# A change to a kernel

A Trainium2 kernel in Tile. Each change is traced through the code before it is run; then its result is given, and at the end why.

## The inputs

From the reference program:

~~~python
D_MODEL = 1024
BATCH = 1
SEQ = 1024
DEPTH = 2
N_A = DEPTH // 2
N_B = DEPTH - N_A
N_VRES = max(N_A - 1, 0)
HEAD_DIM = 64
N_HEADS = D_MODEL // HEAD_DIM
D_FF = 4 * D_MODEL
DECAY_LORA = 64
AAA_LORA = 64
MV_LORA = 32
GATE_LORA = 160
Q_BLOCK = 128
N_MOD = 6
NORM_EPS = 1e-6
GN_EPS = 64e-5
L2_EPS = 1e-12
kernel_name = 'yoco_rwkv7_fox_hybrid'
_drawn_inputs = setup_inputs
def setup_inputs(seed: int = 0) -> dict:
    key = jax.random.key(seed)
    keys = iter(jax.random.split(key, 48))
    f32 = jnp.float32
    def nrm(shape, scale):
        return jax.random.normal(next(keys), shape, f32) * scale
    def unif(shape, lo, hi):
        return jax.random.uniform(next(keys), shape, f32, lo, hi)
    D = D_MODEL
    return {
        'x': nrm((BATCH, SEQ, D), 1.0),
        'c': nrm((BATCH, D), 1.0),
        'mod_w': nrm((DEPTH, D, N_MOD * D), 0.2 * D ** -0.5),
        'mod_b': nrm((DEPTH, N_MOD * D), 0.01),
        'norm_mix_g': 1.0 + nrm((DEPTH, D), 0.02),
        'norm_mlp_g': 1.0 + nrm((DEPTH, D), 0.02),
        'mlp_up': nrm((DEPTH, D, D_FF), D ** -0.5),
        'mlp_down': nrm((DEPTH, D_FF, D), D_FF ** -0.5),
        'rw_mu': unif((N_A, 6, D), 0.0, 1.0),
        'rw_wr': nrm((N_A, D, D), D ** -0.5),
        'rw_wk': nrm((N_A, D, D), D ** -0.5),
        'rw_wv': nrm((N_A, D, D), D ** -0.5),
        'rw_wo': nrm((N_A, D, D), D ** -0.5),
        'rw_w0': unif((N_A, D), -6.0, 0.0),
        'rw_w1': nrm((N_A, D, DECAY_LORA), D ** -0.5),
        'rw_w2': nrm((N_A, DECAY_LORA, D), 0.1 * DECAY_LORA ** -0.5),
        'rw_a0': nrm((N_A, D), 0.1),
        'rw_a1': nrm((N_A, D, AAA_LORA), D ** -0.5),
        'rw_a2': nrm((N_A, AAA_LORA, D), 0.1 * AAA_LORA ** -0.5),
        'rw_g1': nrm((N_A, D, GATE_LORA), D ** -0.5),
        'rw_g2': nrm((N_A, GATE_LORA, D), GATE_LORA ** -0.5),
        'rw_kk': 0.85 + nrm((N_A, D), 0.02),
        'rw_ka': 1.0 + nrm((N_A, D), 0.02),
        'rw_rk': nrm((N_A, N_HEADS, HEAD_DIM), 0.1),
        'rw_lnw': 1.0 + nrm((N_A, D), 0.02),
        'rw_lnb': nrm((N_A, D), 0.01),
        'rw_v0': 1.0 + nrm((N_VRES, D), 0.02),
        'rw_v1': nrm((N_VRES, D, MV_LORA), D ** -0.5),
        'rw_v2': nrm((N_VRES, MV_LORA, D), 0.1 * MV_LORA ** -0.5),
        'kv_norm_g': 1.0 + nrm((D,), 0.02),
        'kv_mod_w': nrm((D, 2 * D), 0.2 * D ** -0.5),
        'kv_mod_b': nrm((2 * D,), 0.01),
        'kv_w': nrm((D, 2 * D + N_HEADS), D ** -0.5),
        'kv_fb': unif((N_HEADS,), 1.0, 5.0),
        'kv_kg': 1.0 + nrm((HEAD_DIM,), 0.02),
        'fx_wqg': nrm((N_B, D, 2 * D), D ** -0.5),
        'fx_qg': 1.0 + nrm((N_B, HEAD_DIM), 0.02),
        'fx_wo': nrm((N_B, D, D), D ** -0.5),
        'final_g': 1.0 + nrm((D,), 0.02),
    }
def setup_inputs(seed=0):
    import zlib
    import numpy as np
    out = dict(_drawn_inputs(seed))
    spreads = {}
    factors = {'norm_mix_g': 2.76,
     'rw_w1': 8.0,
     'rw_w2': 8.0,
     'rw_kk': 4.916,
     'rw_ka': 4.842,
     'rw_lnw': 5.403,
     'rw_lnb': 24.213,
     'kv_norm_g': 8.0,
     'kv_mod_b': 8.0,
     'kv_kg': 8.0,
     'fx_qg': 8.0,
     'final_g': 23.912,
     'norm_mlp_g': 3.259}
    for name, (base, spread) in spreads.items():
        noise = np.random.default_rng([zlib.crc32(name.encode()), seed]).standard_normal(out[name].shape)
        drawn = base * np.exp(spread * noise) if base else spread * noise
        out[name] = __import__('jax').numpy.asarray(drawn.astype(out[name].dtype))
    for name, factor in factors.items():
        out[name] = (out[name] * factor).astype(out[name].dtype)
    return out
~~~

## The kernel

This version passes the check below. Parts that the changes do not touch are left out, as marked.

~~~python
from contextlib import ExitStack
import concourse.bass as bass
import concourse.tile as tile
from concourse import mybir
F32 = mybir.dt.float32
F32R = mybir.dt.float32r
BF16 = mybir.dt.bfloat16
AF = mybir.ActivationFunctionType
ALU = mybir.AluOpType
AX = mybir.AxisListType
PSUM = bass.MemoryType.PSUM
T = 1024
HT = 512
D = 1024
KT = 8
NH = 16
HD = 64
# ... lines 18 to 57 left out
class K:
# ... lines 59 to 64 left out
    def col(self, name, i=0, n=1):
        o = PC[name] + i
        return self.prm[:, o:o + n]
# ... lines 68 to 70 left out
    def t(self):
        return self.tp.tile([128, HT], F32, name="t", tag="t")
# ... lines 73 to 76 left out
    def small(self):
        p, tag, n = self.smalls[self.nsmall % len(self.smalls)]
        self.nsmall += 1
        return p.tile([128, HT], F32, name=tag, tag=tag, bufs=n)
# ... lines 81 to 86 left out
        nc.scalar.copy(out=wh, in_=raw)
# ... lines 88 to 97 left out
    def drain(self, g):
        for _ in g:
            pass
    def beside(self, g, other, n):
        due = 0.0
        while True:
            try:
                next(g)
            except StopIteration as e:
                return e.value
            due += n
            self.take(other, int(due))
            due -= int(due)
    def take(self, g, n):
        for _ in range(n):
            next(g, None)
    def proj(self, hs, src, mts, evac, lead=1):
        mts = list(mts)
        for g in [mts[:lead]] + [[m] for m in mts[lead:]]:
            w = [self.load_w(src(m)) for m in g]
            ps = [[self.bank() for _ in hs] for _ in g]
            for js in ([[j] for j in range(len(hs))] if len(g) > 1 else [range(len(hs))]):
                for k in range(KT):
                    for i in range(len(g)):
                        self.mm3([ps[i][j] for j in js], w[i][0][:, k], w[i][1][:, k], [hs[j] for j in js], k, k == 0, k == KT - 1)
                        yield
            for i, m in enumerate(g):
                for p, h in zip(ps[i], hs):
                    evac(m, h[0], p)
    def split(self, out_h, out_l, src, eng=None):
        self.nc.scalar.copy(out=out_h, in_=src)
# ... lines 129 to 143 left out
        ps = self.small()
# ... lines 145 to 147 left out
    def layer_mod(self, l, j, pool=False):
        o = l * 48 + j * 8
        self.mod(self.ap["modw"][l], j * D, PC[f"modb{l}"] + j * 8, self.md[:, o:o + 8], pool)
    def mdc(self, l, j):
        return self.md[:, l * 48 + j * 8:l * 48 + j * 8 + 8]
    def gains(self, g, sc, out):
        self.nc.vector.scalar_tensor_tensor(out=out, in0=sc, scalar=1.0, in1=g, op0=ALU.add, op1=ALU.mult)
# ... lines 155 to 159 left out
    def rms(self, x, out, direct=False):
        self.drain(self.rms_g(x, out, direct))
    def rms_g(self, x, out, direct=False):
        nc = self.nc
        ps = self.small()
        for k in range(KT):
# ... lines 166 to 169 left out
            else:
                nc.gpsimd.tensor_tensor(out=acc, in0=acc, in1=sq, op=ALU.add)
# ... lines 172 to 174 left out
        nc.scalar.activation(out=out, in_=ps, func=AF.Ln, bias=self.eps)
        nc.scalar.activation(out=out, in_=out, func=AF.Exp, scale=-0.5)
        self.newton(ps, self.eps, out, self.t())
    def normed(self, x, rs, A, sh, hh, hl):
        nc = self.nc
        for k in range(KT):
            t = self.t()
            nc.vector.scalar_tensor_tensor(out=t, in0=x[k], scalar=A[:, k:k + 1], in1=rs, op0=ALU.mult, op1=ALU.mult)
            nc.scalar.activation(out=hh[k], in_=t, func=AF.Identity, bias=sh[:, k:k + 1])
            nc.vector.scalar_tensor_tensor(out=hl[k], in0=t, scalar=sh[:, k:k + 1], in1=hh[k].bitcast(F32), op0=ALU.add, op1=ALU.subtract)
    def pool(self, es, name, bufs=1, side="left", space=None):
        kw = dict(space=space) if space else {}
        return es.enter_context(self.tc.tile_pool(name=name, bufs=bufs, side=side, **kw))
    def run(self, stop=99):
        tc, nc, ap = self.tc, self.nc, self.ap
        V, S = nc.vector, nc.scalar
        with ExitStack() as es:
            cp = self.cp = self.pool(es, "const")
# ... lines 193 to 198 left out
            self.gneps = cp.tile([128, 1], F32, name="gneps")
            V.memset(self.gneps, GN_EPS)
            self.ones_d = cp.tile([128, 128], F32, name="ones_d")
            V.memset(self.ones_d, 1.0 / D)
            self.blk_m = cp.tile([128, 128], F32, name="blk_m")
            V.tensor_scalar(out=self.blk_m, in0=self.cst("blk"), scalar1=1.0 / HD, scalar2=None, op0=ALU.mult)
# ... lines 205 to 209 left out
            S.activation(out=self.cact, in_=self.col("c", 0, 8), func=AF.Tanh, scale=0.5)
            V.tensor_scalar(out=self.cact, in0=self.cact, scalar1=0.5, scalar2=0.5, op0=ALU.mult, op1=ALU.add)
            V.tensor_tensor(out=self.cact, in0=self.cact, in1=self.col("c", 0, 8), op=ALU.mult)
            self.a0h = cp.tile([128, 8], F32, name="a0h")
            V.tensor_scalar(out=self.a0h, in0=self.col("a0", 0, 8), scalar1=0.5, scalar2=None, op0=ALU.mult)
            self.kah = cp.tile([128, 8], F32, name="kah")
            V.tensor_scalar(out=self.kah, in0=self.col("ka", 0, 8), scalar1=0.5, scalar2=None, op0=ALU.mult)
            self.ka1 = cp.tile([128, 8], F32, name="ka1")
            V.tensor_scalar(out=self.ka1, in0=self.col("ka", 0, 8), scalar1=-0.5, scalar2=1.0, op0=ALU.mult, op1=ALU.add)
            self.qg8 = cp.tile([128, 1], F32, name="qg8")
            V.tensor_scalar(out=self.qg8, in0=self.col("qg"), scalar1=-HD ** -0.5, scalar2=None, op0=ALU.mult)
            self.md = cp.tile([128, 112], F32, name="md")
            self.A = cp.tile([128, 40], F32, name="A")
            self.G = cp.tile([128, 32], F32, name="G")
            dr = es.enter_context(tc.tile_pool(name="dram", bufs=1, space=bass.MemoryType.DRAM))
            dt = lambda n, s, d=F32: dr.tile(s, d, name=n)
            for n in ("Rd", "kkd", "kpd", "bd", "VTd", "bvd", "yd", "Gd", "od"):
                setattr(self, n, dt(n, [KT, 128, T]))
            self.Vd = dt("Vd", [T, D])
            self.Qd = [dt(n, [KT, 128, T]) for n in ("Qhd", "Qld")]
            self.K2d = [dt(n, [KT, 128, T]) for n in ("Khd", "Kld")]
            self.V2d = dt("V2d", [NH, 128, 8, 128])
            self.rd = dt("rd", [NH, T])
# ... lines 233 to 239 stand in the diff
            pg = self.pool(es, "pg", space=PSUM)
            self.banks, self.nbank = [(pg, "pj", 2)], 0
# ... lines 242 to 269 stand in the diff
            self.smalls = [(pg, "pms", 1), (px, "pmt", 1)]
            x[1] = self.load_x(self.pool(es, "x1"), 1)
            eh = es.enter_context(ExitStack())
# ... lines 273 to 283 stand in the diff
                    self.layer_mod(1, j)
                    self.take(m1, 40)
                for j in range(2):
                    self.mod(ap["kvmodw"], j * D, PC["kvmodb"] + j * 8, self.md[:, 96 + j * 8:104 + j * 8])
                    self.take(m1, 40)
                for o, j in ((16, 2), (24, 5)):
                    V.tensor_scalar(out=self.G[:, o:o + 8], in0=self.mdc(1, j), scalar1=1.0, scalar2=None, op0=ALU.add)
                self.gains(self.col("nmix1", 0, 8), self.mdc(1, 1), self.A[:, 16:24])
                self.gains(self.col("nmlp1", 0, 8), self.mdc(1, 4), self.A[:, 24:32])
                self.gains(self.col("kvg", 0, 8), self.md[:, 104:112], self.A[:, 32:40])
                self.take(m1, 100)
                rs = self.rs = [xq.tile([128, HT], F32, name=f"rs{j}") for j in range(2)]
                self.rms(x[0], rs[0])
                kv = self.norm_half(x, 0, rs[0], self.A[:, 32:40], self.md[:, 96:104], hp)
                self.drain(m1)
            eg.close()
            for n in self.dbg:
                self.tap(n, getattr(self, n))
            if self.tap_x(x, stop, 3):
                ed.close()
                return
            e3 = es.enter_context(ExitStack())
            hp2 = self.pool(e3, "hp2", 8, side="right")
            q0 = []
            self.phase_kv(x, rs, kv, hp1, lambda: q0.append(self.norm_half(x, 0, rs[0], self.A[:, 16:24], self.mdc(1, 0), hp2)))
            eh.close()
            ex.close()
            if stop <= 4:
                return
            self.phase_fox(x, rs, q0[0], hp, pg)
            e3.close()
            self.phase_out(x, hp, pg, es)
    def norm_half(self, x, j, rs, A, sh, hp):
        hh = [hp.tile([128, HT], F32R, name="hh", tag="hh") for k in range(KT)]
# ... lines 318 to 326 stand in the diff
            for j in range(2):
                for k in range(KT):
                    self.nc.sync.dma_start(out=self.ap["out"][k][:, j * HT:(j + 1) * HT], in_=x[j][k])
        return stop == at
    def load_x(self, pool, j):
        x = [pool.tile([128, HT], F32, name=f"x{j}{k}") for k in range(KT)]
# ... lines 333 to 404 stand in the diff
        w1, a1, g1 = lw
        ps = self.bank()
        for k in range(KT):
            xx = self.shift(h[j][k])
            for w, i, o in ((w1, 1, 0), (a1, 4, 64)):
                nc.tensor.matmul(out=ps[o:o + 64], lhsT=w[:, k], rhs=self.mix(h[j][k], xx, i, k), start=k == 0, stop=k == KT - 1)
                yield
        S.activation(out=self.zt[0:64, s], in_=ps[0:64], func=AF.Tanh)
        S.copy(out=al[:, s], in_=ps[64:128])
# ... lines 414 to 427 stand in the diff
        ident = self.cst("ident")
        j = half
        s = slice(j * HT, (j + 1) * HT)
        def e(n, b=2):
            return ev.tile([128, HT], F32, name=n, tag=n, bufs=b)
        def evac_v(m, j, ps):
            v = e("e0")
            S.copy(out=v, in_=ps)
            nc.sync.dma_start(out=self.VTd[m][:, s], in_=v)
            pt = self.small()
            for i in range(4):
                PE.transpose(out=pt[:, i * 128:(i + 1) * 128], in_=v[:, i * 128:(i + 1) * 128], identity=ident)
            ptv = pt.rearrange("p (g c) -> p g c", c=HD)
            mean = ev.tile([128, 8], F32, name="vm", tag="vm")
            V.tensor_reduce(out=mean, in_=ptv, axis=AX.X, op=ALU.add)
            V.tensor_scalar(out=mean, in0=mean, scalar1=1.0 / HD, scalar2=None, op0=ALU.mult)
            vc = e("e1").rearrange("p (g c) -> p g c", c=HD)
# ... lines 445 to 448 left out
        def evac_r(m, j, ps):
            v = e("e0")
            S.copy(out=v, in_=ps)
            nc.sync.dma_start(out=self.Rd[m][:, s], in_=v)
        def evac_k(m, j, ps):
            kkc = self.col("kk", m)
            a2 = ev.tile([64, 128], F32, name="a2", tag="a2")
            nc.sync.dma_start(out=a2, in_=ap["a2"][m])
            kr, kk, at, kp = e("e0"), e("e1"), e("e2", 1), e("e3", 1)
            S.copy(out=kr, in_=ps)
            S.activation(out=kk, in_=kr, func=AF.Square, scale=kkc)
            pn = self.small()
            PE.matmul(out=pn, lhsT=self.cst("blk"), rhs=kk, start=True, stop=True)
            V.tensor_scalar(out=kk, in0=pn, scalar1=1e-24, scalar2=None, op0=ALU.max)
            pa = self.small()
            PE.matmul(out=pa, lhsT=a2, rhs=al[:, s], start=True, stop=True)
            S.activation(out=at, in_=pa, func=AF.Tanh, scale=0.5, bias=self.a0h[:, m:m + 1])
            S.activation(out=kk, in_=kk, func=AF.Ln)
            S.activation(out=kk, in_=kk, func=AF.Exp, scale=-0.5)
            V.scalar_tensor_tensor(out=kk, in0=kr, scalar=kkc, in1=kk, op0=ALU.mult, op1=ALU.mult)
            S.activation(out=kp, in_=at, func=AF.Identity, scale=self.kah[:, m:m + 1], bias=self.ka1[:, m:m + 1])
            V.tensor_tensor(out=kp, in0=kp, in1=kr, op=ALU.mult)
            V.scalar_tensor_tensor(out=at, in0=at, scalar=1.0, in1=kk, op0=ALU.add, op1=ALU.mult)
# ... lines 472 to 475 left out
        for k in range(KT):
            x = self.mix(h[j][k], self.shift(h[j][k]), mu, k)
            a = xj.tile([128, HT], F32R, name="xh", tag="xh")
            b = xj.tile([128, HT], F32R, name="xl", tag="xl")
# ... lines 480 to 482 left out
        yield from self.proj([(j, hh, hl)], lambda m: ap[w][m], range(KT), evac, lead=2)
# ... lines 484 to 487 left out
    def mix(self, h, xx, j, k):
        o = self.t()
        self.nc.vector.scalar_tensor_tensor(out=o, in0=xx, scalar=self.col("mu", j * 8 + k), in1=h[:, 1:HT + 1], op0=ALU.mult, op1=ALU.add)
        return o
    def phase_wkv(self, es):
        tc, nc, ap = self.tc, self.nc, self.ap
        V, S, G, PE = nc.vector, nc.scalar, nc.gpsimd, nc.tensor
        ident = self.cst("ident")
        H = (slice(0, 64), slice(64, 128))
        C = 8
        W = C * HD
        wp = self.pool(es, "wkv", 2)
        pm = self.pool(es, "pm", space=PSUM)
        def lng(n, shape, bufs=2):
            return wp.tile(shape, F32, name=n, tag=n, bufs=bufs)
        def bank(n, bufs=1):
            return pm.tile([128, 512], F32, name=n, tag=n, bufs=bufs)
        P = lng("P", [128, C, HD + 1], 1)
        V.memset(P[:, :, 0:1], 1.0)
        Dm, Dt = lng("Dm", [128, C, HD], 1), lng("Dt", [128, C, HD], 1)
        for d in (Dm, Dt):
            G.memset(d, 0.0)
        eye = lng("eye", [64, 16, 16], 1)
        G.memset(eye, 0.0)
        G.memset(eye.rearrange("p a b -> p (a b)")[:, 0:256:17], 1.0)
# ... lines 513 to 515 left out
        def each(lhs, rhs, rows=64, r0=0, o0=0, n=64, ps=None):
            ps = ps if ps is not None else bank("pl", 2)
            for c in range(C):
                for e in range(2):
                    b, o = e * 64 + r0, e * 64 + o0
                    PE.matmul(out=ps[o:o + rows, c * n:(c + 1) * n], lhsT=lhs(b, c), rhs=rhs(b, c), start=True, stop=True)
                if c == 3 and n == 64:
                    yield
            yield
            return ps[:, 0:C * n].rearrange("p (c t) -> p c t", t=n)
        def early(u, w):
            j, p = divmod(u, KT)
            ts = slice(j * W, (j + 1) * W)
            w2 = lng("w2", [65, 128])
            nc.sync.dma_start(out=w2, in_=ap["w2"][p])
            ar = lng("ar", [128, 2, C, HD], 3)
            bk = lng("bk", [128, 2, C, HD])
            for dst, src in ((ar[:, 0], self.kkd), (bk[:, 0], self.bd), (bk[:, 1], self.kpd), (ar[:, 1], self.Rd)):
                nc.sync.dma_start(out=dst.rearrange("p c t -> p (c t)"), in_=src[p][:, ts])
            sg, Pi = lng("sg", [128, W], 1), lng("Pi", [128, W], 1)
# ... lines 536 to 542 stand in the diff
            ps = bank("pe")
            for i in range(4):
                PE.matmul(out=ps[:, i * 128:(i + 1) * 128], lhsT=sg[:, i * 128:(i + 1) * 128], rhs=self.cst("tri64"), start=True, stop=True)
            yield
            S.activation(out=P[:, :, 1:], in_=c3(ps), func=AF.Exp, scale=-DECAY)
            S.activation(out=Pi, in_=ps, func=AF.Exp, scale=DECAY)
            pc = lng("pc", [128, C], 3)
            G.tensor_copy(out=pc, in_=P[:, :, HD])
            V.scalar_tensor_tensor(out=bk[:, 0], in0=bk[:, 0], scalar=0.5, in1=c3(Pi), op0=ALU.mult, op1=ALU.mult)
            V.scalar_tensor_tensor(out=ar[:, 0], in0=ar[:, 0], scalar=-1.0, in1=P[:, :, 0:64], op0=ALU.mult, op1=ALU.mult)
            lb = lng("lb", [128, C, HD])
            ps = yield from each(lambda b, c: bk[b:b + 64, 0, c], lambda b, c: ar[b:b + 64, 0, c], ps=bank("pe"))
            V.tensor_tensor(out=lb, in0=ps, in1=mask[:, :, 0:64].broadcast_to([128, C, HD]), op=ALU.mult)
            nc.sync.dma_start(out=self.Ld[u], in_=lb)
            kr = lng("kr", [128, W], 1)
            G.tensor_tensor(out=c3(kr), in0=bk[:, 1], in1=ar[:, 1], op=ALU.mult)
            V.tensor_tensor(out=bk[:, 1], in0=bk[:, 1], in1=c3(Pi), op=ALU.mult)
            V.tensor_tensor(out=ar[:, 1], in0=ar[:, 1], in1=P[:, :, 1:], op=ALU.mult)
            lblk = lng("lblk", [64, 16, 16], 1)
# ... lines 562 to 565 left out
            ti = lng("ti", [64, 2, 16, 16], 1)
            tm = lng("tm", [64, 128], 1)
            t16 = ti[:, 0]
            V.tensor_copy(out=t16, in_=eye)
            for s in range(15):
# ... lines 571 to 573 left out
                V.tensor_tensor(out=t16[:, s + 1:, :m], in0=t16[:, s + 1:, :m], in1=t3, op=ALU.add)
            V.tensor_copy(out=ti[:, 1], in_=t16.rearrange("p a b -> p b a"))
            nc.sync.dma_start(out=self.T16d[u].rearrange("i q f -> q i f"), in_=ti.rearrange("p i a b -> p i (a b)"))
            rk = lng("rk", [128, 128], 1)
            V.tensor_scalar(out=rk, in0=self.cst("blk"), scalar1=self.col("rk", p), scalar2=None, op0=ALU.mult)
            bv = lng("bv", [128, W], 1)
            nc.sync.dma_start(out=bv, in_=self.VTd[p][:, ts])
            ps = bank("pe")
            PE.matmul(out=ps, lhsT=rk, rhs=kr, start=True, stop=True)
            yield
            V.tensor_tensor(out=bv, in0=ps, in1=bv, op=ALU.mult)
            nc.sync.dma_start(out=self.bvd[p][:, ts], in_=bv)
            w.update(ar=ar, bk=bk, lb=lb, pc=pc)
        def late(u, w):
            j, p = divmod(u, KT)
            ts = slice(j * W, (j + 1) * W)
# ... lines 590 to 596 left out
            v = lng("v", [128, C, HD])
            for e in range(2):
                nc.sync.dma_start(out=v[H[e]], in_=self.Vd[ts, p * 128 + e * 64:p * 128 + (e + 1) * 64].rearrange("(c s) d -> s c d", s=64))
            lm, mb = lng("lm", [128, C, 2, HD]), lng("mb", [128, C, HD])
# ... lines 601 to 615 left out
            G.tensor_tensor(out=l16, in0=lb, in1=m16, op=ALU.mult)
            x1 = lng("x1", [128, C, HD], 1)
            tt = lng("tt", [128, C, HD])
            ta = lng("ta", [128, C, 32], 1)
            x2 = lng("x2", [128, C, 32], 1)
            ps = yield from each(lambda b, c: l16[b:b + 64, c], lambda b, c: Dm[b:b + 64, c])
            S.copy(out=x1, in_=ps)
            ps = yield from each(lambda b, c: Dt[b:b + 32, c, 0:32], lambda b, c: x1[b:b + 32, c, 0:32], rows=32, n=32)
            ps2 = yield from each(lambda b, c: x1[b:b + 64, c], lambda b, c: Dt[b:b + 64, c])
            for e in range(2):
                r = slice(e * 64, e * 64 + 32)
                V.tensor_tensor(out=ta[r], in0=ps[r], in1=Dm[r, :, 0:32], op=ALU.add)
            V.tensor_tensor(out=tt, in0=ps2, in1=Dt, op=ALU.add)
            ps = yield from each(lambda b, c: lb[b:b + 32, c, 32:64], lambda b, c: ta[b:b + 32, c], rows=32, o0=32, n=32)
            for e in range(2):
                r = slice(e * 64 + 32, e * 64 + 64)
                S.copy(out=x2[r], in_=ps[r])
            ps = yield from each(lambda b, c: x2[b:b + 32, c], lambda b, c: tt[b:b + 32, c, 32:64], rows=32, r0=32, n=32)
            for e in range(2):
                r = slice(e * 64, e * 64 + 32)
                S.copy(out=tt[r, :, 32:64], in_=ps[r])
            w.update(v=v, lm=lm, mb=mb, bt=bt, kt=kt, tt=tt)
        def chain(u, w):
            j, p = divmod(u, KT)
            ar, v, lm, mb, bt, kt, tt, pc = (w[n] for n in ("ar", "v", "lm", "mb", "bt", "kt", "tt", "pc"))
            yp = bank("py")
            st = sp = None
            if j:
                st = self.sv[:, p]
                sp = lng("sp", [128, HD])
                G.tensor_scalar(out=sp, in0=st, scalar1=pc[:, 0:1], scalar2=None, op0=ALU.mult)
            def both(ps, lhs, rhs, start, stop):
                for e in range(2):
                    ins = PE.matmul(out=ps[H[e]], lhsT=lhs[H[e]], rhs=rhs[H[e]], start=start, stop=stop)
                return ins
            for c in range(C):
                first, last = j == 0 and c == 0, j == 1 and c == C - 1
# ... lines 653 to 656 left out
                xs = lng("xs", [128, HD])
                yield ins, S.copy(out=xs, in_=ps)
                ps = bank("pq")[:, 0:HD]
                ins = both(ps, tt[:, c], xs, True, True)
                us = lng("us", [128, HD])
                yield ins, V.tensor_copy(out=us, in_=ps)
                old, ins2 = st, None
                if not last:
                    ps = bank("pq")[:, 0:HD]
                    both(ps, kt[:, c], v[:, c], True, False)
                    both(ps, bt[:, c], us, False, True)
                    st = lng("st", [128, HD], 3) if c + 1 < C else self.sv[:, p]
                    if first:
                        ins2 = V.tensor_scalar(out=st, in0=ps, scalar1=pc[:, c:c + 1], scalar2=None, op0=ALU.mult)
                    else:
                        ins2 = V.scalar_tensor_tensor(out=st, in0=ps, scalar=pc[:, c:c + 1], in1=sp, op0=ALU.mult, op1=ALU.add)
                    if c + 1 < C:
                        sp = lng("sp", [128, HD])
                        G.tensor_scalar(out=sp, in0=st, scalar1=pc[:, c + 1:c + 2], scalar2=None, op0=ALU.mult)
                y = yp[:, c * HD:(c + 1) * HD]
                if not first:
# ... lines 678 to 686 stand in the diff
                g[2] += g[1]
# ... lines 688 to 706 stand in the diff
                        ins = next(ch, None)
                    if ins is None:
                        break
                    with ExitStack() as ea:
                        for i in ins:
                            if i is not None and self.GATE:
# ... lines 713 to 749 stand in the diff
        return j, hh, hl
    def residual(self, x, gain):
        def evac(m, j, ps):
            self.nc.vector.scalar_tensor_tensor(out=x[j][m], in0=ps, scalar=gain[:, m:m + 1], in1=x[j][m], op0=ALU.mult, op1=ALU.add)
        return evac
    def out_fox(self, x, j, hp):
        hh, hl = [], []
        for k in range(KT):
            t = self.t()
            self.nc.sync.dma_start(out=t, in_=self.od[k][:, j * HT:(j + 1) * HT])
            hh.append(hp.tile([128, HT], F32R, name="hh", tag="hh"))
            hl.append(hp.tile([128, HT], F32R, name="hl", tag="hl"))
            self.split(hh[k], hl[k], t)
        yield from self.proj([(j, hh, hl)], lambda m: self.ap["fwo"][m], range(KT), self.residual(x, self.G[:, 16:24]))
    def mlp(self, x, l, js, hp, md):
        nc, ap = self.nc, self.ap
        hs = []
        for j in js:
            rs = md.tile([128, HT], F32, name="mr", tag="mr", bufs=2)
            yield from self.rms_g(x[j], rs)
            hs.append(self.norm_half(x, j, rs, self.A[:, 8 + 16 * l:16 + 16 * l], self.mdc(l, 3), hp))
        gain = self.G[:, 8 + 16 * l:16 + 16 * l]
        mid = {}
        def up(c):
            def evac(m, j, ps):
                h = mid[m, j] = md.tile([128, HT], F32R, name="mh", tag="mh"), md.tile([128, HT], F32R, name="ml", tag="ml")
                r = md.tile([128, HT], F32, name="mr", tag="mr", bufs=2)
                nc.scalar.activation(out=r, in_=ps, func=AF.Relu)
                nc.vector.tensor_tensor(out=r, in0=r, in1=r, op=ALU.mult)
                self.split(*h, r)
            yield from self.proj(hs, lambda m: ap["up"][l][m], range(c * 2, c * 2 + 2), evac, lead=2 if c == 0 else 1)
        def down(c):
            ms = [[(j, [mid[c * 2 + k, j][0] for k in range(2)], [mid[c * 2 + k, j][1] for k in range(2)]) for j in js]][0]
            evac = self.residual(x, gain)
            for q in range(2):
                wh, wl = self.load_w(ap["down"][l][c * 2 + q], (128, 2, 4, 128))
                for i in range(4):
                    ps = [self.bank() for _ in js]
                    for k in range(2):
                        self.mm3(ps, wh[:, k, i], wl[:, k, i], ms, k, k == 0, k == 1)
                        yield
                    for j, p in zip(js, ps):
                        evac(q * 4 + i, j, p)
        yield from up(0)
        for c in range(1, 16):
            yield from up(c)
            yield from down(c - 1)
        yield from down(15)
    def evac_norm(self, ev, dst, gain, n):
        nc = self.nc
        V, S, PE = nc.vector, nc.scalar, nc.tensor
        st = []
        def f(m, j, ps):
            sq = ev.tile([128, HT], F32, name="sq", tag="sq")
            S.activation(out=sq, in_=ps, func=AF.Square)
            pn = self.small()
            PE.matmul(out=pn, lhsT=self.blk_m, rhs=sq, start=True, stop=True)
            st.append((m, j, ps, pn, ev.tile([128, HT], F32, name="rn", tag="rn"), sq))
            if len(st) < n:
                return
            for m, j, ps, pn, rn, sq in st:
                S.activation(out=rn, in_=pn, func=AF.Ln, bias=self.eps)
# ... lines 812 to 822 left out
    def query(self, hs, ev):
        nc = self.nc
        norm = self.evac_norm(ev, self.Qd, self.qg8, 1)
# ... lines 826 to 833 left out
    def phase_kv(self, x, rs, kv, hp1, q0):
        tc, nc, ap = self.tc, self.nc, self.ap
        V, S, PE = nc.vector, nc.scalar, nc.tensor
        ident = self.cst("ident")
        with ExitStack() as es:
            ev = self.pool(es, "evq", 2)
            self.rms(x[1], rs[1])
            def er(n, b=2):
                return ev.tile([128, HT], F32R, name=n, tag=n, bufs=b)
            norm = self.evac_norm(ev, self.K2d, self.col("kg"), 2)
# ... lines 844 to 858 left out
            hs = [kv, self.norm_half(x, 1, rs[1], self.A[:, 32:40], self.md[:, 96:104], hp1)]
# ... lines 860 to 908 left out
            self.drain(g)
    def phase_fox(self, x, rs, q0, hp, pg):
        q1 = self.norm_half(x, 1, rs[1], self.A[:, 16:24], self.mdc(1, 0), hp)
        with ExitStack() as ea:
            wp = self.pool(ea, "att0", 2)
            ev = self.pool(ea, "evq2", 2)
# ... lines 915 to 923 left out
            self.drain(q)
    def phase_out(self, x, hp, pg, es):
        with ExitStack() as em:
            md = self.pool(em, "mid1", 3, side="right")
# ... lines 928 to 930 left out
            m0 = first()
# ... lines 932 to 938 left out
            hp1 = self.pool(es, "hp1", 8)
            md1 = self.pool(es, "mid2", 6)
            self.take(m0, self.NF)
            self.drain(self.out_fox(x, 1, hp1))
            m1 = self.mlp(x, 1, (1,), hp1, md1)
            self.take(m1, 2)
            self.drain(m0)
        self.take(m1, 100)
        self.phase_final(x, 0)
        self.drain(m1)
# ... lines 949 to 953 left out
    def attend(self, half, wp, psa):
        tc, nc = self.tc, self.nc
        V, S, G, PE = nc.vector, nc.scalar, nc.gpsimd, nc.tensor
# ... lines 957 to 988 left out
                o = psa.tile([128, 512], F32, name="ps", tag="ps", bufs=2)
# ... lines 990 to 1075 left out
    def phase_final(self, x, j):
        nc = self.nc
        rs = self.rs[j]
# ... lines 1079 to 1142 left out
~~~

## The check

Each version is built for the chip and then run in the instruction-level simulator with its race detector on. The run must end, and the outputs must be finite and agree with the reference within bounds. A version can fail by a data race, a semaphore race, a deadlock, NaN or inf, wrong values, a read of memory that it has not written, or a refusal by the build. The simulator fills memory that was never written with NaN and refuses most reads of bytes that still belong to an earlier tile. Tile gives a tile its slot at its first write; tiles of one tag take their slots in the order in which the code first writes them, while other ready work may be reordered; a deadlock over slots is found when the kernel is built.

## Change 1, to the kernel above

~~~diff
--- before.py
+++ after.py
@@ -233,7 +233,7 @@
             self.Fd = dt("Fd", [NH, 2, T])
             self.Ld = dt("Ld", [2 * KT, 128, 8, HD])
             self.T16d = dt("T16d", [2 * KT, 2, 64, 256])
-            self.gad = dt("gad", [160, T])
+            self.gad = dt("gad", [128, T])
             self.tp = self.pool(es, "tmp", 4)
             self.wp = self.pool(es, "wring", 3)
             self.weng = nc.gpsimd
@@ -242,28 +242,34 @@
             self.smalls, self.nsmall = [(pg, "pms", 1)], 0
             er = es.enter_context(ExitStack())
             zp = self.pool(er, "zp")
-            self.zt = zp.tile([65, T], F32, name="zt")
+            self.zt = zp.tile([128, T], F32, name="zt")
             self.sv = zp.tile([128, KT, HD], F32, name="sv")
-            self.phase_rwkv(stop)
+            el = es.enter_context(ExitStack())
+            dense = self.phase_rwkv(stop, el)
+            if stop <= 1:
+                return
+            units = self.phase_wkv(er)
+            e1 = es.enter_context(ExitStack())
+            ed = es.enter_context(ExitStack())
+            eg = es.enter_context(ExitStack())
+            x = [None, None]
+            wo = lambda m: ap["wo"][m]
+            def beside():
+                yield from dense
+                el.close()
+                self.xq = self.pool(e1, "x0", side="right")
+                x[0] = self.load_x(self.xq, 0)
+                self.hp = self.pool(ed, "hp", 8, side="right")
+                self.mid = self.pool(eg, "mid", 3, side="right")
+                hs = self.gated(0, self.hp)
+                yield from self.proj([hs], wo, range(KT), self.residual(x, self.G[:, 0:8]), lead=2)
+                yield from self.mlp(x, 0, (0,), self.hp, self.mid)
+            m0 = beside()
+            units(m0)
+            xq, hp, md = self.xq, self.hp, self.mid
+            er.close()
             if stop <= 2:
                 return
-            e1 = es.enter_context(ExitStack())
-            x = [None, None]
-            xq = self.pool(e1, "x0", side="right")
-            x[0] = self.load_x(xq, 0)
-            ed = es.enter_context(ExitStack())
-            hp = self.pool(ed, "hp", 8, side="right")
-            eg = es.enter_context(ExitStack())
-            gp = self.pool(eg, "gp", 2, side="right")
-            md = self.pool(eg, "mid", 3, side="right")
-            def beside():
-                hs = yield from self.gated(0, hp, gp)
-                yield from self.proj([hs], lambda m: ap["wo"][m], range(KT), self.residual(x, self.G[:, 0:8]), lead=2)
-                yield from self.mlp(x, 0, (0,), hp, md)
-            m0 = beside()
-            self.units(range(8, 16), m0, self.NB)
-            self.wkv.close()
-            er.close()
             ex = es.enter_context(ExitStack())
             px = self.pool(ex, "px", space=PSUM)
             self.banks = [(pg, "pj", 2)] * 2 + [(px, "pk", 4)] * 4
@@ -273,11 +279,12 @@
             hp1 = self.pool(eh, "hp1", 8)
             with ExitStack() as e2:
                 self.mp = self.pool(e2, "mp")
-                gp1 = self.pool(e2, "gp1", 2)
-                hs = self.beside(self.gated(1, hp1, gp1), m0, 2)
-                self.drain(self.proj([hs], lambda m: ap["wo"][m], range(KT), self.residual(x, self.G[:, 0:8]), lead=2))
+                hs = self.gated(1, hp1)
+                self.take(m0, self.ND[0])
+                self.drain(self.proj([hs], wo, range(KT), self.residual(x, self.G[:, 0:8]), lead=2))
                 m1 = self.mlp(x, 0, (1,), hp1, md)
                 self.take(m1, 2)
+                self.take(m0, self.ND[1])
                 self.drain(m0)
                 self.take(m1, 40)
                 for j in range(6):
@@ -318,9 +325,11 @@
         hl = [hp.tile([128, HT], F32R, name="hl", tag="hl") for k in range(KT)]
         self.normed(x[j], rs, A, sh, hh, hl)
         return j, hh, hl
-    NA = 1.5
-    NW = (3, 2)
-    NB = 2.6
+    NA = 1.55
+    NW = (2, 2)
+    NB = 2.3
+    NG = 0.25
+    ND = (16, 40)
     GATE = True
     def tap_x(self, x, stop, at):
         if stop == at:
@@ -333,72 +342,65 @@
         for k in range(KT):
             self.nc.sync.dma_start(out=x[k], in_=self.ap["xT"][k][:, j * HT:(j + 1) * HT])
         return x
-    def phase_rwkv(self, stop):
+    def phase_rwkv(self, stop, es):
         tc, nc, ap = self.tc, self.nc, self.ap
         V, S, G = nc.vector, nc.scalar, nc.gpsimd
-        with ExitStack() as es:
-            hp1 = self.pool(es, "h1", side="right")
-            ev = self.pool(es, "ev", 2, side="right")
-            xj = self.pool(es, "xj", 8, side="right")
-            al = hp1.tile([64, T], F32, name="al")
-            lw = [hp1.tile([128, KT, n], F32, name=f"lw{n}{i}") for i, n in enumerate((64, 64, 160))]
-            h = [None, [hp1.tile([128, HT + 1], F32, name=f"hb{k}") for k in range(KT)]]
-            with ExitStack() as eh, ExitStack() as ep:
-                hp0 = self.pool(eh, "h0", side="right")
-                self.mp = self.pool(eh, "mp", side="right")
-                pa = self.pool(ep, "pa", space=PSUM)
-                banks = self.banks
-                self.banks = banks * 2 + [(pa, "pk", 4)] * 4
-                h[0] = [hp0.tile([128, HT + 1], F32, name=f"ha{k}") for k in range(KT)]
-                xp = self.pool(ep, "xin")
-                x = [self.load_x(xp, 0), None]
-                for t, n in zip(lw, ("w1", "a1", "g1")):
-                    nc.gpsimd.dma_start(out=t, in_=ap[n])
-                rs = [xp.tile([128, HT], F32, name=f"rs{j}") for j in range(2)]
-                def norm(j):
-                    for k in range(KT):
-                        if j == 0:
-                            G.memset(h[0][k][:, 0:1], 0.0)
-                        else:
-                            G.tensor_copy(out=h[1][k][:, 0:1], in_=h[0][k][:, HT:HT + 1])
-                        t = self.t()
-                        V.scalar_tensor_tensor(out=t, in0=x[j][k], scalar=self.A[:, k:k + 1], in1=rs[j], op0=ALU.mult, op1=ALU.mult)
-                        S.activation(out=h[j][k][:, 1:], in_=t, func=AF.Identity, bias=self.mdc(0, 0)[:, k:k + 1])
-                G.memset(self.zt[64:65], 1.0)
-                self.rms(x[0], rs[0], True)
-                self.layer_mod(0, 1)
-                self.gains(self.col("nmix0", 0, 8), self.mdc(0, 1), self.A[:, 0:8])
-                self.layer_mod(0, 0)
-                norm(0)
-                x[1] = self.load_x(xp, 1)
-                self.drain(self.stream(h, 0, 0, xj, ev, al))
-                self.rms(x[1], rs[1])
-                norm(1)
-                self.layer_mod(0, 2)
-                self.drain(self.lora(h, 0, lw, al))
-                self.layer_mod(0, 3)
-                self.drain(self.stream(h, 0, 1, xj, ev, al))
-                for j in (4, 5):
-                    self.layer_mod(0, j)
-                V.tensor_scalar(out=self.G[:, 0:8], in0=self.mdc(0, 2), scalar1=1.0, scalar2=None, op0=ALU.add)
-                V.tensor_scalar(out=self.G[:, 8:16], in0=self.mdc(0, 5), scalar1=1.0, scalar2=None, op0=ALU.add)
-                self.gains(self.col("nmlp0", 0, 8), self.mdc(0, 4), self.A[:, 8:16])
-                self.banks = banks
-                k0 = self.stream(h, 0, 2, xj, ev, al)
-                self.take(k0, 17)
-            if stop <= 1:
-                return
-            self.wkv = ExitStack()
-            self.units = self.phase_wkv(self.wkv)
-            def beside():
-                yield from k0
-                yield from self.stream(h, 1, 0, xj, ev, al)
-                yield from self.lora(h, 1, lw, al)
-                for i in (1, 2):
-                    yield from self.stream(h, 1, i, xj, ev, al)
-            g = beside()
-            self.units(range(8), g, self.NA)
-            self.drain(g)
+        hp1 = self.pool(es, "h1", side="right")
+        ev = self.pool(es, "ev", 2, side="right")
+        xj = self.pool(es, "xj", 8, side="right")
+        al = hp1.tile([64, T], F32, name="al")
+        lw = [hp1.tile([128, KT, n], F32, name=f"lw{n}{i}") for i, n in enumerate((64, 64, 160))]
+        h = [None, [hp1.tile([128, HT + 1], F32, name=f"hb{k}") for k in range(KT)]]
+        with ExitStack() as eh, ExitStack() as ep:
+            hp0 = self.pool(eh, "h0", side="right")
+            self.mp = self.pool(eh, "mp", side="right")
+            pa = self.pool(ep, "pa", space=PSUM)
+            banks = self.banks
+            self.banks = banks * 2 + [(pa, "pk", 4)] * 4
+            h[0] = [hp0.tile([128, HT + 1], F32, name=f"ha{k}") for k in range(KT)]
+            xp = self.pool(ep, "xin")
+            x = [self.load_x(xp, 0), None]
+            for t, n in zip(lw, ("w1", "a1", "g1")):
+                nc.gpsimd.dma_start(out=t, in_=ap[n])
+            rs = [xp.tile([128, HT], F32, name=f"rs{j}") for j in range(2)]
+            def norm(j):
+                for k in range(KT):
+                    if j == 0:
+                        G.memset(h[0][k][:, 0:1], 0.0)
+                    else:
+                        G.tensor_copy(out=h[1][k][:, 0:1], in_=h[0][k][:, HT:HT + 1])
+                    t = self.t()
+                    V.scalar_tensor_tensor(out=t, in0=x[j][k], scalar=self.A[:, k:k + 1], in1=rs[j], op0=ALU.mult, op1=ALU.mult)
+                    S.activation(out=h[j][k][:, 1:], in_=t, func=AF.Identity, bias=self.mdc(0, 0)[:, k:k + 1])
+            G.memset(self.zt[64:65], 1.0)
+            self.rms(x[0], rs[0], True)
+            self.layer_mod(0, 1)
+            self.gains(self.col("nmix0", 0, 8), self.mdc(0, 1), self.A[:, 0:8])
+            self.layer_mod(0, 0)
+            norm(0)
+            x[1] = self.load_x(xp, 1)
+            self.drain(self.stream(h, 0, 0, xj, ev, al))
+            self.rms(x[1], rs[1])
+            norm(1)
+            self.layer_mod(0, 2)
+            self.drain(self.lora(h, 0, lw, al))
+            self.layer_mod(0, 3)
+            self.drain(self.stream(h, 0, 1, xj, ev, al))
+            for j in (4, 5):
+                self.layer_mod(0, j)
+            V.tensor_scalar(out=self.G[:, 0:8], in0=self.mdc(0, 2), scalar1=1.0, scalar2=None, op0=ALU.add)
+            V.tensor_scalar(out=self.G[:, 8:16], in0=self.mdc(0, 5), scalar1=1.0, scalar2=None, op0=ALU.add)
+            self.gains(self.col("nmlp0", 0, 8), self.mdc(0, 4), self.A[:, 8:16])
+            self.banks = banks
+            k0 = self.stream(h, 0, 2, xj, ev, al)
+            self.take(k0, 17)
+        def beside():
+            yield from k0
+            yield from self.stream(h, 1, 0, xj, ev, al)
+            yield from self.lora(h, 1, lw, al)
+            for i in (1, 2):
+                yield from self.stream(h, 1, i, xj, ev, al)
+        return beside()
     def lora(self, h, j, lw, al):
         nc, S = self.nc, self.nc.scalar
         s = slice(j * HT, (j + 1) * HT)
@@ -414,14 +416,14 @@
         ps = [self.bank() for _ in range(2)]
         for k in range(KT):
             xg = self.mix(h[j][k], self.shift(h[j][k]), 5, k)
-            for p, o, n in ((ps[0], 0, 128), (ps[1], 128, 32)):
-                nc.tensor.matmul(out=p[0:n], lhsT=g1[:, k, o:o + n], rhs=xg, start=k == 0, stop=k == KT - 1)
+            for p, o, n in ((ps[0], 0, 128), (ps[1][96:128], 128, 32)):
+                nc.tensor.matmul(out=p, lhsT=g1[:, k, o:o + n], rhs=xg, start=k == 0, stop=k == KT - 1)
                 yield
-        for p, o, n in ((ps[0], 0, 128), (ps[1], 128, 32)):
-            g = self.t()
-            S.activation(out=g[0:n], in_=p[0:n], func=AF.Tanh, scale=0.5)
-            nc.gpsimd.tensor_scalar(out=g[0:n], in0=g[0:n], scalar1=0.5, scalar2=0.5, op0=ALU.mult, op1=ALU.add)
-            nc.sync.dma_start(out=self.gad[o:o + n, s], in_=g[0:n])
+        g = self.t()
+        for a, p in ((g, ps[0]), (self.zt[96:128, s], ps[1][96:128])):
+            S.activation(out=a, in_=p, func=AF.Tanh, scale=0.5)
+            nc.gpsimd.tensor_scalar(out=a, in0=a, scalar1=0.5, scalar2=0.5, op0=ALU.mult, op1=ALU.add)
+        nc.sync.dma_start(out=self.gad[:, s], in_=g)
     def stream(self, h, half, which, xj, ev, al):
         nc, ap = self.nc, self.ap
         V, S, PE = nc.vector, nc.scalar, nc.tensor
@@ -536,7 +538,7 @@
             ps = bank("pe")
             for i in range(4):
                 t = ts.start + i * 128
-                PE.matmul(out=ps[:, i * 128:(i + 1) * 128], lhsT=self.zt[:, t:t + 128], rhs=w2, start=True, stop=True)
+                PE.matmul(out=ps[:, i * 128:(i + 1) * 128], lhsT=self.zt[0:65, t:t + 128], rhs=w2, start=True, stop=True)
             yield
             S.activation(out=sg, in_=ps, func=AF.Tanh, scale=0.5)
             G.tensor_scalar(out=sg, in0=sg, scalar1=0.5, scalar2=0.5, op0=ALU.mult, op1=ALU.add)
@@ -678,9 +680,34 @@
                     both(y, old, ar[:, 1, c], True, False)
                 both(y, v[:, c], lm[:, c, 1], first, False)
                 yield both(y, us, mb[:, c], False, True), ins2
-            yc = lng("yc", [128, W], 1)
-            S.copy(out=yc, in_=yp)
-            nc.sync.dma_start(out=self.yd[p][:, j * W:(j + 1) * W], in_=yc)
+            w["y"] = y = lng("y", [128, W])
+            S.copy(out=y, in_=yp)
+        gate_a = {}
+        def gate(u, w):
+            j, p = divmod(u, KT)
+            s = slice(j * W, (j + 1) * W)
+            y, bv, rs = w["y"], self.t(), self.t()
+            if p == 0:
+                gate_a[j] = lng("ga", [128, W], 1)
+                nc.sync.dma_start(out=gate_a[j], in_=self.gad[:, s])
+            g2 = lng("g2", [128, 2, 128], 1)
+            nc.sync.dma_start(out=g2[:, 0], in_=ap["g2"][p][0:128])
+            nc.sync.dma_start(out=g2[96:128, 1], in_=ap["g2"][p][128:160])
+            nc.sync.dma_start(out=bv, in_=self.bvd[p][:, s])
+            S.activation(out=rs, in_=y, func=AF.Square)
+            ps = self.small()
+            PE.matmul(out=ps, lhsT=self.blk_m, rhs=rs, start=True, stop=True)
+            yield
+            S.activation(out=rs, in_=ps, func=AF.Ln, bias=self.gneps)
+            S.activation(out=rs, in_=rs, func=AF.Exp, scale=-0.5)
+            V.scalar_tensor_tensor(out=y, in0=y, scalar=self.col("lnw", p), in1=rs, op0=ALU.mult, op1=ALU.mult)
+            V.scalar_tensor_tensor(out=y, in0=y, scalar=self.col("lnb", p), in1=bv, op0=ALU.add, op1=ALU.add)
+            ps = self.small()
+            PE.matmul(out=ps, lhsT=g2[:, 0], rhs=gate_a[j], start=True, stop=False)
+            PE.matmul(out=ps, lhsT=g2[96:128, 1], rhs=self.zt[96:128, s], start=False, stop=True)
+            yield
+            V.tensor_tensor(out=y, in0=y, in1=ps, op=ALU.mult)
+            nc.sync.dma_start(out=self.yd[p][:, s], in_=y)
         ws = [{} for _ in range(2 * KT)]
         def step(gens):
             for g in gens:
@@ -688,19 +715,19 @@
                 while g[2] >= 1:
                     g[2] -= 1
                     next(g[0], None)
-        def units(us, beside, n):
-            if us[0] == 0:
-                self.drain(early(0, ws[0]))
-                self.drain(late(0, ws[0]))
-                self.drain(early(1, ws[1]))
-            for u in us:
+        def units(beside):
+            self.drain(early(0, ws[0]))
+            self.drain(late(0, ws[0]))
+            self.drain(early(1, ws[1]))
+            last = iter(())
+            for u in range(2 * KT):
                 def prep():
                     if u + 1 < 2 * KT:
                         yield from late(u + 1, ws[u + 1])
                     if u + 2 < 2 * KT:
                         yield from early(u + 2, ws[u + 2])
                 pg = prep()
-                gens = [[pg, 1.1, 0.0], [beside, n, 0.0]]
+                gens = [[pg, 1.1, 0.0], [last, self.NG, 0.0], [beside, self.NA if u < 6 else self.NB, 0.0]]
                 ch = chain(u, ws[u])
                 while True:
                     with tc.high_priority():
@@ -713,37 +740,15 @@
                                 ea.enter_context(tc.issue_after(i.ins))
                         step(gens)
                 self.drain(pg)
-                ws[u] = None
+                self.drain(last)
+                last = gate(u, ws[u])
+            self.drain(last)
         return units
-    def gated(self, j, hp, gp):
-        tc, nc, ap = self.tc, self.nc, self.ap
-        V, S, PE = nc.vector, nc.scalar, nc.tensor
-        s = slice(j * HT, (j + 1) * HT)
-        ga = gp.tile([128, HT], F32, name="ga", tag="ga", bufs=1)
-        gb = gp.tile([32, HT], F32, name="gb", tag="gb", bufs=1)
-        nc.sync.dma_start(out=ga, in_=self.gad[0:128, s])
-        nc.sync.dma_start(out=gb, in_=self.gad[128:160, s])
+    def gated(self, j, hp):
         hh, hl = [], []
         for k in range(KT):
-            g2a, g2b = (gp.tile([r, 128], F32, name=n, tag=n) for r, n in ((128, "g2a"), (32, "g2b")))
-            nc.sync.dma_start(out=g2a, in_=ap["g2"][k][0:128])
-            nc.sync.dma_start(out=g2b, in_=ap["g2"][k][128:160])
-            t, bv, rs = self.t(), self.t(), self.t()
-            nc.sync.dma_start(out=t, in_=self.yd[k][:, s])
-            nc.sync.dma_start(out=bv, in_=self.bvd[k][:, s])
-            S.activation(out=rs, in_=t, func=AF.Square)
-            ps = self.small()
-            PE.matmul(out=ps, lhsT=self.blk_m, rhs=rs, start=True, stop=True)
-            yield
-            S.activation(out=rs, in_=ps, func=AF.Ln, bias=self.gneps)
-            S.activation(out=rs, in_=rs, func=AF.Exp, scale=-0.5)
-            V.scalar_tensor_tensor(out=t, in0=t, scalar=self.col("lnw", k), in1=rs, op0=ALU.mult, op1=ALU.mult)
-            V.scalar_tensor_tensor(out=t, in0=t, scalar=self.col("lnb", k), in1=bv, op0=ALU.add, op1=ALU.add)
-            ps = self.small()
-            PE.matmul(out=ps, lhsT=g2a, rhs=ga, start=True, stop=False)
-            PE.matmul(out=ps, lhsT=g2b, rhs=gb, start=False, stop=True)
-            yield
-            V.tensor_tensor(out=t, in0=t, in1=ps, op=ALU.mult)
+            t = self.t()
+            self.nc.sync.dma_start(out=t, in_=self.yd[k][:, j * HT:(j + 1) * HT])
             hh.append(hp.tile([128, HT], F32R, name="hh", tag="hh"))
             hl.append(hp.tile([128, HT], F32R, name="hl", tag="hl"))
             self.split(hh[k], hl[k], t)
~~~

### Trace

1. Hunks in order.
 - `gad` goes from 160 to 128 rows.
 - `zt` goes from 65 to 128 partitions.
 - `run`: `phase_rwkv(stop, el)` returns a generator `dense`. `units(m0)` drives all 16 units, and `beside()` chains dense work, `el.close()`, the right-hand pools, `gated(0)`, proj and mlp.
 - Second half: `gated(1, hp1)` becomes a plain call, with two `take`s on `m0`.
 - Constants: NA 1.55, NB 2.3, NG 0.25, ND, NW.
 - `phase_rwkv` is dedented, its pools now on `el`.
 - `lora`: the last 32 gate rows go to PSUM and `zt` partitions 96 to 127.
 - `early`: `zt[0:65]`.
 - `chain`: tile `y` (2 slots) replaces `yc`; the store to `yd` leaves `chain`. A new generator `gate` holds tags `ga`, `g2`, two `t` tiles and two `pms` tiles, and writes `yd`.
 - `units`: one loop, with `last` as a third generator.
 - `gated` only loads `yd` and splits.

2. `zt` and `gad`. Partitions 0 to 63 come from Tanh of `ps[0:64]`, 64 from the memset, 96 to 127 from the new Tanh. Readers are `zt[0:65]` and `zt[96:128, s]`, so 65 to 95 are never read. `gad[:, s]` receives the full 128-row `g`. `gate_a[1]` is loaded in gate(8), in unit 9, after lora of half 1. Closed.

3. Operand legality. `ps[1][96:128]` takes K=128, M=32 at column tile 96, an allowed start. `g2[96:128, 1]` and `zt[96:128, s]` both start at 96, which the Trainium skill allows as a row tile (0/32/64/96). The preceding matmul on all 128 rows shares row groups with it, so it is not a neighbouring disjoint row tile. ACT reads and writes the same partitions; GpSimd touches only SBUF. Closed.

4. Slots. `y` has 2: unit u's is written at the chain's end and used in unit u+1, where `self.drain(last)` ends it before unit u+2's chain has a successor. `ga` has 1: gate(7) is drained at the end of unit 8, before gate(8) runs. `g2` has 1, with gates running one after another. Does holding `bv` and `rs` (tag `t`, 4 slots) across a yield create a cycle? Their releasing ops need only `ps`, whose matmul is traced before the yield, and `y`; neither needs a later tile. Two slots remain for other users. No cycle is visible. PSUM stays at pj 2 + pms 1 + pl 2 + pe + py + pq = 8 banks.

5. Space. `wkv` gains 2 KiB (`y`), 2 KiB (`ga`) and 1 KiB (`g2`). Pool totals include left-out lines, so the sum cannot be formed. Later `gp` is gone. Left open as a small risk.

6. Pool stacks. `el.close()` closes xj, ev and h1 on the right after `dense` ends; x0, hp and mid follow on the right. `er.close()` later closes pm, wkv and zp. Order is last-in first-out on each side. `self.xq` exists after `units` only if `beside` got that far; step 8 shows that it did.

7. Who writes `yd` before `gated(0)` reads it? The only write is now the last line of `gate(u)`:
 `nc.sync.dma_start(out=self.yd[p][:, s], in_=y)`.
 `last = gate(u, ws[u])` is set after unit u's chain, so gate(u) runs in unit u+1. `yd[7]`, half 0, is therefore written in unit 8 at the earliest and `yd[6]` in unit 7. The reader is `hs = self.gated(0, self.hp)`, a plain function with no yield, loading `yd[k][:, 0:512]` for k = 0..7 in one `next` of `m0`. Nothing in `beside` waits for unit 8. The order depends on the step rates alone.

8. Count the `next` calls that `dense` takes.
 - A stream through `proj` with lead=2: first group 8 × 2 = 16 yields, six singles of 8 = 48, total 64.
 - `take(k0, 17)` already used 17, leaving 47. The passing code's early(0) and early(1) need `kkd[0]` and `kkd[1]` right after that, so 17 = 16 + 1 fits a stream with no yields ahead of `proj`.
 - lora: 8 × 2 plus 8 × 2 = 32.
 - Sum: 47 + 64 + 32 + 64 + 64 = 271 yields; call 272 runs past `dense`.
 Now supply. `chain` yields three times per c, 8 × 3 = 24 steps per unit. For u = 0..5 the rate 1.55 gives 37.2, so 37 calls, since the counter restarts at 0.0 each unit; 6 × 37 = 222. In unit 6 the rate is 2.3: 50 more calls are reached at step 22 (50.6). Call 272 falls in unit 6.

9. Could left-out lines move this past unit 8? By the end of unit 7 supply is 222 + 55 + 55 = 332 calls, so 61 hidden yields would be needed. The earlier code issued at most 8 × 36 = 288 calls through unit 7, and early(8), run within unit 6, needed `kkd[0]` of half 1, i.e. call 224 by this count, when 6 × 36 = 216 to 252 calls had gone. So at most about 28 yields can be hidden before that point, and only the 48 plain `proj` yields follow it. 271 + 28 = 299, still within unit 7. Extra yields in the left-out chain lines would raise both sides alike. The finding stands.

10. State at step 22 of unit 6. gate(0) to gate(4) are drained. gate(5) is `last`; at 0.25 its calls come at steps 4, 8 and 12, so `yd[5]` is written. gate(6) and gate(7) have not been created. Thus `yd[6][:, 0:512]` and `yd[7][:, 0:512]` have no earlier writer. Tile orders the later gate writes after these loads as WAR, so there is no race; the loads simply take unwritten DRAM.

11. Consequence. Unwritten memory holds NaN. `t` for k = 6, 7 goes through `self.split(hh[k], hl[k], t)` into the `wo` projection; contraction over k spreads NaN to every output column, then `self.residual` puts it into `x[0]`, and mlp and the kv half inherit it.

12. Remaining places. `gated(1)` runs after `self.drain(last)`, so half 1 of `yd` is complete. early(8) needs `kkd[0]` by call 224, reached at the first step of unit 6, ahead of its start after late(7). Both close.

13. Weighing. Space is only possible; the early `yd` read is independent of the engine schedule because it is fixed in trace order. Its access is in bounds and its tile is a live DRAM buffer, so NaN is the expected first symptom, with an unwritten-read report as the other name for the same fault. Forecast: NaN reaches the first half of `x` and the output.

Verdict before the run: it produces NaN or inf (chance of passing: 5 in 100).

### Result

The version produced NaN or inf.

~~~text
NonfiniteError: yd_97 has 65536 nan elements, 100%
~~~

## Trying a fix

Steps 7 to 11 found this. `yd_97` with 65536 NaN elements, 100%, is one whole 128 x 512 load in `gated(0)`, made while `yd[6]` and `yd[7]` are unwritten. A repair must hold that load until `gate(7)` has issued its store.

~~~diff
--- before.py
+++ after.py
@@ -262,4 +262,6 @@
                 self.hp = self.pool(ed, "hp", 8, side="right")
                 self.mid = self.pool(eg, "mid", 3, side="right")
+                while self.done < KT - 1:
+                    yield
                 hs = self.gated(0, self.hp)
                 yield from self.proj([hs], wo, range(KT), self.residual(x, self.G[:, 0:8]), lead=2)
@@ -330,5 +332,5 @@
     NB = 2.3
     NG = 0.25
-    ND = (16, 40)
+    ND = (102, 40)
     GATE = True
     def tap_x(self, x, stop, at):
@@ -684,4 +686,5 @@
             S.copy(out=y, in_=yp)
         gate_a = {}
+        self.done = -1
         def gate(u, w):
             j, p = divmod(u, KT)
@@ -709,4 +712,5 @@
             V.tensor_tensor(out=y, in0=y, in1=ps, op=ALU.mult)
             nc.sync.dma_start(out=self.yd[p][:, s], in_=y)
+            self.done = u
         ws = [{} for _ in range(2 * KT)]
         def step(gens):
~~~

The wait ends at step 12 of unit 8, after `gate(7)` stores. About 415 of 772 calls remain for proj and mlp instead of 501; raising `ND[0]` by 86 restores m0's position before the second projection, so held banks and `mh` slots stay as planned. Pools still open before the wait, so `self.xq` exists. The unformed SBUF total was evidently accepted by the build. Remaining risk: a new slot cycle, or a race hidden by the NaN. Chance of passing: 80 in 100.

The patched version passed the check.

The run confirms that holding the load back until `gate(7)` has issued its store ends the fault; the patched version was not run on a chip. By the same count, `beside` issues nothing from step 22 of unit 6 to step 12 of unit 8. `ND = (102, 40)` was not tested alone. `early` still reads `kkd`, `bd` and `kpd` of half 1 behind streams paced only by `NA` and `NB`. At these rates the patched version passed; a guard there would keep the order if the rates or the number of yields change.

## Why change 1 failed

Tile records dependencies in the order of the trace: a read traced before its writer gets no dependency on it. The simulator's NaN fill exposes this.

In the first kernel `yd` was stored at each chain's end and `gated(0)` came after `self.units(range(8), g, self.NA)`. By the code, the failing version on a chip would load whatever that DRAM held and could compute wrong values (not run).

The trace in hindsight. Steps 7, 8 and 10 decided it, and all three hold: `yd` moved to a gate one unit late, with the reader paced only by rates. Steps 8 and 9 rest partly on left-out `stream` and chain lines; the results agree with them. Step 11's spread into `x[0]` was not seen, since the failing run stopped at `yd`. Step 5's open space doubt is settled for the build: the patched version keeps those tiles and passed. The lines closed in steps 2 to 4 also stand in the patched version, which says nothing of a chip.

To carry over. When a store moves from a producer into a generator that runs a unit later, count on which call the reader is traced, and check that this call comes after the last store. Where only pacing rates put it there, the order holds for those rates and that number of yields; a line that waits for the store holds for any.
